# A change to a kernel

A Trainium2 kernel in raw Bass. Each change is traced through the code before it is run; then its result is given, and at the end why.

## The inputs

From the reference program:

~~~python
D_MODEL = 1024
BATCH = 1
SEQ = 256
DEPTH = 2
D_MIX = D_MODEL
HEAD_DIM = 64
A_HEADS = 4
A_WIDTH = A_HEADS * HEAD_DIM
A_CHUNK = 128
B_HEADS = 8
B_DK = 64
B_DV = 64
B_WIDTH = B_HEADS * B_DV
B_CONV = 4
B_CHUNK = 64
C_HEADS = 4
C_DK = 32
C_DV = 64
C_KEY = C_HEADS * C_DK
C_WIDTH = C_HEADS * C_DV
C_RANK = 16
C_TAU = 16.0
C_CHUNK = 64
D_FF = 2816
ALPHA = (2.0 * DEPTH) ** 0.25
BETA_INIT = (8.0 * DEPTH) ** -0.25
EPS = 1e-5
SPLITS = (A_WIDTH, A_WIDTH,
          3 * B_WIDTH, B_WIDTH, B_HEADS, B_HEADS,
          C_KEY, C_KEY, C_WIDTH, C_WIDTH, C_RANK)
D_IN = sum(SPLITS)
DEPTH_2 = 1
MIX_WIDTH = D_MODEL
A_WIDTH_2 = MIX_WIDTH // 2
B_WIDTH_2 = MIX_WIDTH - A_WIDTH_2
A_HEADS_2 = A_WIDTH_2 // HEAD_DIM
B_HEADS_2 = B_WIDTH_2 // (2 * HEAD_DIM)
DIL_PATTERNS = ((128, 1), (512, 4), (2048, 16))
BAND_BLOCK = 128
Q_BLOCK = 128
N_EXPERTS = 32
TOP_K = 4
D_FF_2 = D_MODEL
SWIGLU_LIMIT = 7.0
SWIGLU_ALPHA = 1.702
MOE_BLOCK = 128
RMS_EPS = 1e-6
def setup_inputs(seed=0):
    out = dict(first_inputs(seed))
    for name, value in second_inputs(seed + 1).items():
        if name != "x":
            out[name + "_2"] = value
    return out
def setup_inputs(seed=0):
    import zlib
    import numpy as np
    out = dict(_drawn_inputs(seed))
    spreads = {}
    factors = {'sgu_ln_g': 5.6,
     'sgu_ln_b': 8.0,
     'gla_gate_up': 2.705,
     'gla_gate_b': 5.015,
     'gla_norm_g': 2.787,
     'norm1_g_2': 3.433,
     'a_q_norm_g_2': 8.0,
     'a_k_norm_g_2': 8.0,
     'b_q_norm_g_2': 6.852,
     'b_k_norm_g_2': 6.672,
     'lambda_q1_2': 62.232,
     'lambda_k1_2': 200.0,
     'lambda_q2_2': 3.185,
     'diff_norm_g_2': 4.298,
     'b_router_2': 17.279,
     'b_gate_up_2': 38.856,
     'b_down_2': 48.944,
     'norm2_g_2': 2.814}
    for name, (base, spread) in spreads.items():
        noise = np.random.default_rng([zlib.crc32(name.encode()), seed]).standard_normal(out[name].shape)
        drawn = base * np.exp(spread * noise) if base else spread * noise
        out[name] = jnp.asarray(drawn.astype(out[name].dtype))
    for name, factor in factors.items():
        out[name] = (out[name] * factor).astype(out[name].dtype)
    return out
~~~

## The kernel

This version passes the check below. Parts that the changes do not touch are left out, as marked.

~~~python
import math
from contextlib import ExitStack
import concourse.bass as bass
from concourse import mybir
F32 = mybir.dt.float32
ALU = mybir.AluOpType
ACT = mybir.ActivationFunctionType
AX = mybir.AxisListType.X
P = 128
RING = 6
EXTRA, APART = 6, 18
SLOT = 2048
# ... lines 13 to 28 left out
class Chain:
    def __init__(self, engine, sem):
        self.engine, self.sem, self.n = engine, sem, 0
    def __call__(self, ins):
        self.n += 1
        ins.then_inc(self.sem, 1)
        self.engine.wait_ge(self.sem, self.n)
# ... lines 36 to 49 left out
class Chip:
    def __init__(self, nc, D, T):
# ... lines 52 to 58 left out
        self.psum = nc.alloc_psum_tensor("banks", [P, 8, 512], F32)
# ... lines 60 to 76 left out
        self.pick = w.take(5)
# ... lines 78 to 86 left out
        *self.full, self.used = semaphores(nc, "ring", RING + 1)
# ... lines 88 to 90 left out
        self.once = semaphores(nc, "once", EXTRA)
    def slot(self, n):
        return n % RING
    def arrived(self, pe, n):
        pe.wait_ge(self.full[self.slot(n)], 16 * (n // RING + 1))
    def issue(self, sp, loads, lo, hi):
        for n in range(lo, min(hi, len(loads))):
            if n >= RING:
                sp.wait_ge(self.used, n - RING + 1)
            src = loads[n]
            dst = self.ring[:, self.slot(n), 0:src.shape[1] * src.shape[2]]
            sp.dma_start(dst.rearrange("p (a b) -> p a b", a=src.shape[1]), src)\
              .then_inc(self.full[self.slot(n)], 16)
# ... lines 104 to 149 left out
def post_norm(chip, s, gamma_beta, y_done, skip, eps, free_bank, between):
    nc, D = chip.nc, chip.D
    H = D // 2
# ... lines 153 to 158 left out
    def vector(dve, chain):
        def sum_of(tt, h):
            a = 32 * tt
            dve.wait_ge(*y_done[2 * tt + h])
            part = tmp[:, tt, h * H:h * H + H]
# ... lines 164 to 238 left out
def ffn_phase(chip, s, spent, l, loads, base, F, FT, gamma_beta, skip, room, b_ada, rows_before, mod_before, on_gpsimd=None, columns=()):
# ... lines 240 to 244 left out
    down_rows = w.take(2 * 2 * SLOT).rearrange("p (b s n) -> p b s n", b=2, s=2)
# ... lines 246 to 248 left out
    psum = chip.psum
# ... lines 250 to 269 left out
    def sum_ada(pe):
        pe.wait_ge(chip.used, base + load_ada(ADA_ROWS - 1) + 1)
# ... lines 272 to 274 left out
    n_sync, n_vector, n_tensor, n_scalar = post_norm(chip, s, gamma_beta, [(s["down"], STEPS + i) for i in range(2 * NT)],
                                                     skip, chip.eps[:, 1:2], TURN, sum_ada)
    with nc.Block() as block:
# ... lines 278 to 294 left out
        def _(pe):
# ... lines 296 to 305 left out
            def gate_up(ft, tt):
                if tt == 0:
                    pe.wait_ge(chip.used, base + load_gu(ft) + 2)
                pe.wait_ge(s["hidden"], NT * (ft - 1) + tt + 1)
                n = 0
                for k in range(KD):
                    for xp, wp in PASSES:
                        rows = pairs[:, ft % 2, wp, :, :].rearrange("p q (k n) -> p q k n", k=KD)[:, :, k, :]
                        m = nc.tensor.matmul(psum[:, GU + tt, :], x_parts[:, xp, k, tt * P:tt * P + P], rows,
                                             start=(n == 0), stop=(n == 3 * KD - 1))
                        n += 1
                m.then_inc(s[f"gu{tt}"], 1)
            def turn(ft):
                pe.wait_ge(s["hidden"], NT * ft + NT)
                if ft >= 2:
                    pe.wait_ge(s["hidden_low"], ft - 1)
                for tt in range(NT):
                    for c in range(C):
                        j = tt * C + c
                        m = nc.tensor.transpose(psum[:, TURN + ft % 2, j * P:j * P + P],
                                                hidden[:, tt, c * P:c * P + P], chip.ident)
                m.then_inc(s["turned"], 1)
# ... lines 328 to 337 left out
            def down(ft):
                pe.wait_ge(s["hidden_low"], ft + 1)
                pe.wait_ge(chip.used, base + load_y(ft) + 1)
                last = ft == STEPS - 1
                if last:
                    for tt in range(NT):
                        for h in range(2):
                            for step in (ft - 1, ft) if tt and h else (ft,):
                                for c in range(C):
                                    for hp, wp in PASSES:
                                        m = product(step, tt, c, hp, wp, h)
                            m.then_inc(s["down"], 1)
                    return
                for tt in range(NT if ft + 2 < STEPS else 1):
                    for c in range(C):
                        for hp, wp in PASSES:
                            for h in range(2):
                                m = product(ft, tt, c, hp, wp, h)
                m.then_inc(s["down"], 1)
# ... lines 357 to 369 left out
        def _(pool):
            pool.sem_clear(spent)
            pool.wait_ge(chip.used, base + 2)
# ... lines 373 to 378 left out
        def _(act):
            def lead(i):
                chip.arrived(act, base + i)
                nc.scalar.copy(split_place(i)[0], chip.ring[:, chip.slot(base + i), :]).then_inc(s["lead"], 1)
# ... lines 383 to 391 left out
            for ft in range(STEPS):
                silu(ft, 1)
                tiles = of_step(ft)
                early = 1 if ft == 0 else len(tiles)
                for i in tiles[:early]:
                    if i == load_y(ft + 1) and ft:
                        act.wait_ge(s["down"], ft)
# ... lines 399 to 401 left out
                act.wait_ge(s["turned"], ft + 1)
                if ft >= 2:
                    act.wait_ge(s["down"], ft - 1)
# ... lines 405 to 410 left out
        def _(dve):
            chain = Chain(dve, s["chain"])
            tt_op = nc.vector.tensor_tensor
            def low(i):
                dve.wait_ge(s["lead"], split_done[i] + 1)
                a, b = split_place(i)
                tt_op(b, chip.ring[:, chip.slot(base + i), :], a.bitcast(F32), ALU.subtract).then_inc(chip.used, 1)
            def ada(k):
# ... lines 419 to 422 left out
                dve.wait_ge(chip.used, n)
                nc.vector.scalar_tensor_tensor(ada_acc, chip.ring[:, chip.slot(n), 0:ADA_BLOCK], chip.cs[:, k:k + 1],
                                               ada_acc, ALU.mult, ALU.add).then_inc(chip.used, 1)
            def product(ft, tt):
                dve.wait_ge(s["gate"], NT * ft + tt + 1)
                if ft:
                    dve.wait_ge(s["turned"], ft)
# ... lines 430 to 434 left out
            tt_op(x_parts[:, 1, :, :], chip.xT, x_parts[:, 0, :, :].bitcast(F32), ALU.subtract).then_inc(chip.used, 2)
# ... lines 436 to 438 left out
            for ft in range(STEPS):
                product(ft, 1)
                tiles = of_step(ft)
# ... lines 442 to 446 left out
                dve.wait_ge(s["turned"], ft + 1)
# ... lines 448 to 460 left out
def masks(chip, pool, chain):
# ... lines 462 to 484 left out
    full = chip.gla_own[:, 0:P]
# ... lines 486 to 502 left out
def constants(chip, s, x_in, c_in, loads):
    nc, NT = chip.nc, chip.NT
    c_rows = chip.norm_gb[0:8, 0, 0:P]
    with nc.Block() as block:
# ... lines 507 to 524 left out
        def _(pe):
            pe.wait_ge(s["x"], 16)
            pe.wait_ge(s["ident"], 1)
            for tt in range(NT):
                for k in range(chip.KD):
                    m = nc.tensor.transpose(chip.psum[:, 2 * tt + k // 4, (k % 4) * P:(k % 4) * P + P],
                                            chip.x[:, tt, k * P:k * P + P], chip.ident)
                    if k % 4 == 3:
                        m.then_inc(s["turned"], 1)
            pe.wait_ge(s["c"], 16)
            nc.tensor.transpose(chip.psum[:, 4, 0:8], c_rows, chip.ident[0:8, 0:8]).then_inc(s["turned"], 1)
# ... lines 536 to 539 left out
        def _(act):
            for tt in range(NT):
                act.wait_ge(s["turned"], 2 * tt + 1)
                nc.scalar.copy(*block_of(tt, 0))
            act.wait_ge(s["turned"], 5)
            nc.scalar.activation(chip.cs, chip.psum[:, 4, 0:8], ACT.Silu)
        @block.vector
        def _(dve):
            for tt in range(NT):
                dve.wait_ge(s["turned"], 2 * tt + 2)
# ... lines 550 to 554 left out
A_W, B_W, C_K, C_V = 256, 512, 128, 256
# ... lines 556 to 562 left out
H_A, H_Z, H_M = 0, 512, 1024
H_COL = {M0: H_M, M0 + MT: H_M + MT, 0: H_A, Z0: H_Z}
BETA, DECAY, CQ, CK, CV, CR, CG = (H_M + v for v in (0, 8, 16, 144, 272, 528, 784))
# ... lines 566 to 581 left out
def mix_phase(chip, s, spent, l, loads, base, par, gamma_beta, skip, room, rows_before, mod_before):
    nc, D, KD, NT = chip.nc, chip.D, chip.KD, chip.NT
    psum, ident = chip.psum, chip.ident
# ... lines 585 to 629 left out
    gate_up, gate_b, glowT = w.take(P), w.take(P), take3(NT, P)
    sp, spa, lg = take3(NT, 136), take3(NT, 136), take3(NT, 136)
# ... lines 632 to 646 left out
    with nc.Block() as block:
# ... lines 648 to 691 left out
        def _(pe):
            mm = nc.tensor.matmul
            def unit(n, k0=0, k1=KD):
# ... lines 695 to 714 left out
                if k1 == KD:
                    m.then_inc(*((s["unit"], 1) if half == 0 else (chip.used, 2)))
# ... lines 717 to 746 left out
            def cumulate():
                pe.wait_ge(s["lg"], 1)
                for tt in range(NT):
                    bank = psum[:, 7 - tt, :]
# ... lines 751 to 906 left out
            def output(tt, j):
# ... lines 908 to 916 left out
                part = chip.ring[:, chip.slot(n), :].rearrange("p (c n) -> p c n", c=2)
# ... lines 918 to 923 left out
                if tt:
                    m.then_inc(chip.used, 1)
# ... lines 926 to 985 left out
        def _(act):
            copy, func = nc.scalar.copy, nc.scalar.activation
            def evac(n):
                t, half = divmod(n, 2)
                kind, c0, cols = WIN_TILES[t]
                act.wait_ge(*((s["unit"], t + 1) if half == 0 else (chip.used, base + 2 * t + 2)))
# ... lines 992 to 997 left out
            def silu(t):
                act.wait_ge(s["conv"], t + 1)
                part = conv[:, 4 * t:4 * t + 4, :]
                func(part, part, ACT.Silu).then_inc(s["silu"], 1)
# ... lines 1002 to 1028 left out
            part = h[:, :, CR:CR + 256]
            func(part, part, ACT.Silu).then_inc(s["silu_cr"], 1)
# ... lines 1031 to 1067 left out
            for q in range(1, LEVELS + 1):
# ... lines 1069 to 1076 left out
                if q == 1:
                    act.wait_ge(s["evac"], 12)
                    part = h[:, :, 0:2 * A_W]
                    func(part, part, ACT.Gelu_apprx_tanh).then_inc(s["gelu"], 1)
# ... lines 1081 to 1097 left out
            part = h[:, :, H_Z:H_Z + 512]
            func(part, part, ACT.Silu).then_inc(s["silu_z"], 1)
# ... lines 1100 to 1112 left out
        def _(dve):
# ... lines 1114 to 1135 left out
            def take_back(t, bank):
                for n in (2 * t, 2 * t + 1):
                    dve.wait_ge(s["back"], n + 1)
                    cp(qkv[:, n % 2, 512 * t:512 * t + 512], psum[:, bank + n % 2, :]).then_inc(s["tok"], 1)
# ... lines 1140 to 1193 left out
            def spatial_gate():
                dve.wait_ge(s["sgu_mm"], 1)
                for i in range(4):
                    part = h[:, :, 64 * i:64 * i + 64]
# ... lines 1198 to 1232 left out
            turned = psum[:, 6, :].rearrange("p (t a n) -> p t a n", t=NT, a=2)
# ... lines 1234 to 1273 left out
            for tt in range(NT):
                part = oc[:, tt, :, :]
# ... lines 1276 to 1345 left out
HD = 64
# ... lines 1347 to 1349 left out
NE, TOP = 32, 4
# ... lines 1351 to 1363 left out
        self.gate2 = w.take(chip.D)
# ... lines 1365 to 1376 left out
def down_quad(w_down, e, j):
    return w_down[0:1, ds1(e), 4 * j * P:4 * j * P + 4 * P, :].rearrange("a e (p c) n -> (a e p) (c n)", p=P)
def down_pair(w_down, e, k):
    j, c = divmod(k, 2)
    return down_quad(w_down, e, j)[:, c * SLOT:c * SLOT + SLOT]
FREE_EARLY = 3
def once_rows(w_gate_up, w_down, i):
    return down_pair(w_down, APART - 1, i) if i < 4 else gate_up_rows(w_gate_up, APART + 1, i - 4)
# ... lines 1385 to 1392 left out
class AttendRoom:
    def __init__(self, chip, parts, later, words, routed):
# ... lines 1395 to 1407 left out
        self.away, self.count, self.far = (w.take(WIDE) for _ in range(3))
# ... lines 1409 to 1420 left out
        self.ones, self.before = w.take(P), w.take(P)
# ... lines 1422 to 1426 left out
        self.once = [last, acc, words[:, 2 * SLOT:3 * SLOT], later[:, 0:SLOT],
# ... lines 1428 to 1432 left out
def attend_phase(chip, s, spent, routed, room, par, loads, base, n_project, b_down, mod_row, w_gate_up, b_gate_up, w_down, rows_before):
    nc, D, KD, NT = chip.nc, chip.D, chip.KD, chip.NT
    psum, ident = chip.psum, chip.ident
# ... lines 1436 to 1445 left out
    halves = [slice(64 * c, 64 * c + 64) for c in range(2)]
# ... lines 1447 to 1458 left out
    with nc.Block() as block:
        @block.sync
        def _(sp):
            row = lambda v: v[0:1, :].to_broadcast([P, v.shape[1]])
            column = lambda v: v.rearrange("a (k p) -> p (a k)", p=P)
            small = [(room.dg, row(diff_g)), (room.br, row(b_router)),
                     (room.wr, w_router[0:1, :, :].rearrange("a (k p) e -> p (a k) e", p=P)),
                     (routed.gate2, mod_row[0:1, 5 * D:6 * D].to_broadcast([P, D]))]
            small += [(lam4[:, i, :], row(v)) for i, v in enumerate((lq1, lk1, lq2, lk2))]
            thin = [(room.gains[r, i:i + 1], v[0:1, :].rearrange("a d -> d a")) for i, v in enumerate((a_q, a_k, b_q, b_k))
                    for r in halves]
# ... lines 1470 to 1495 left out
            for i in range(FREE_EARLY):
                if i == FREE_EARLY - 1:
                    sp.wait_ge(s["mixT"], 1 + STEPS)
                sp.dma_start(room.once[i], once_rows(w_gate_up, w_down, i)).then_inc(chip.once[i], 16)
            sp.wait_ge(s["mod"], 64)
        @block.gpsimd
        def _(pool):
# ... lines 1503 to 1511 left out
            chain(nc.gpsimd.memset(room.count, 1.0))
            chain(sel(out=room.count[:, P:2 * P], in_=room.count[:, P:2 * P], compare_op=ALU.is_ge, fill=0.0, base=0,
                      pattern=[[1, P]], channel_multiplier=-1))
            pool.wait_ge(s["count"], 1)
            for m, fill in ((room.count, 0.0), (room.far, FAR)):
# ... lines 1517 to 1533 left out
        def _(pe):
# ... lines 1535 to 1545 left out
            def unit(u):
                t, part = divmod(u, 4)
                pe.wait_ge(s["low"], u + 1)
                if part == 0 and t >= 2:
                    pe.wait_ge(s["evac"], t - 1)
                first = True
                for j in range(2):
                    k = 2 * part + j
                    if t == 0:
                        pe.wait_ge(s["x_low"], k + 1)
                    for tt in range(NT):
                        for xp, wp in PASSES:
# ... lines 1558 to 1560 left out
                            if first and u % 2:
                                m.then_inc(chip.used, 1)
                            first = False
                m.then_inc(s["split_used"], 1)
            def turn_heads(n):
# ... lines 1566 to 1568 left out
                bank = (4, 6, 0, 2)[n]
                for tt in range(NT):
                    for g in range(4):
                        m = nc.tensor.transpose(psum[:, bank + tt, g * P:g * P + P], heads(n)[:, tt, g * P:g * P + P], ident)
                m.then_inc(s["heads_turned"], 1)
            def score(n):
# ... lines 1575 to 1582 left out
                for tt, (a, b) in enumerate(PIECES):
                    for c in range(2):
                        r = halves[c]
# ... lines 1586 to 1623 left out
            def output(k, tts=(0, 1)):
# ... lines 1625 to 1628 left out
                part = chip.ring[:, chip.slot(n), :].rearrange("p (c n) -> p c n", c=2)
                for tt in tts:
                    for half in range(2):
                        m = mm(psum[:, 2 * tt + half, :], chip.xT[:, k, tt * P:tt * P + P],
                               part[:, k % 2, half * 512:half * 512 + 512], start=(k == 0), stop=(k == KD - 1))
                    if tt == 0 and k == KD - 1:
                        m.then_inc(s["mixed"], 1)
                if k % 2 and tts[-1] == 1:
                    m.then_inc(chip.used, 1)
# ... lines 1638 to 1735 left out
        def _(act):
            copy, func = nc.scalar.copy, nc.scalar.activation
            def lead(u):
# ... lines 1739 to 1742 left out
                copy(split[:, u % 4, 0, :], chip.ring[:, chip.slot(base + u // 2), 1024 * (u % 2):1024 * (u % 2) + 1024])\
# ... lines 1744 to 1747 left out
            def evac(t):
                act.wait_ge(s["split_used"], 4 * t + 4)
                bank = 2 * (t % 2)
                copy(proj[:, :, 512 * t:512 * t + 512], psum[:, bank:bank + 2, :]).then_inc(s["evac"], 1)
# ... lines 1752 to 1759 left out
            def take_keys(kind):
                act.wait_ge(s["heads_turned"], 2 * kind + 2)
                bank = (6, 2)[kind]
                copy(kT[kind].rearrange("p g (t n) -> p t g n", t=NT),
                     psum[:, bank:bank + 2, :].rearrange("p t (g n) -> p t g n", g=4)).then_inc(s["k_T"], 1)
            def exps(n):
                act.wait_ge(s["t_max"], n + 1)
                for c in range(2):
                    for tt, (a, b) in enumerate(PIECES):
                        i = 2 * c + tt
                        part = t_buf[:, n % 2, c, a:b]
                        m = func(part, part, ACT.Exp, scale=ATT_SCALE, bias=peak(n)[:, i:i + 1],
# ... lines 1772 to 1844 left out
            copy(chip.bias_table[halves[0], :], bias_raw[halves[0], :]).then_inc(s["bias_lead"], 1)
            act.wait_ge(s["bias_lead"], 1)
            copy(chip.bias_low[halves[1], :], bias_raw[halves[1], :]).then_inc(s["bias_lead"], 1)
# ... lines 1848 to 1892 left out
        def _(dve):
# ... lines 1894 to 1896 left out
            def low(u):
                dve.wait_ge(s["lead"], u + 1)
                tt_op(split[:, u % 4, 1, :], chip.ring[:, chip.slot(base + u // 2), 1024 * (u % 2):1024 * (u % 2) + 1024],
# ... lines 1900 to 1911 left out
            def count_hits(bits):
                chain(ts(room.dmask, room.distance, bits, None, ALU.bitwise_and))
                chain(ts(room.hit, room.dmask, 0, None, ALU.is_equal))
                m = tt_op(room.count, room.count, room.hit, ALU.add)
                if bits == 3:
                    chain(m)
                else:
                    m.then_inc(s["count"], 1)
# ... lines 1920 to 1933 left out
            def finish_count():
                dve.wait_ge(s["ln_out"], 1)
                chain(ts(room.count, room.count, 0.0, FAR, ALU.is_equal, ALU.mult))
                chain(stt(room.count, room.hit, 1 / ATT_SCALE, room.count, ALU.mult, ALU.add))
# ... lines 1938 to 1944 left out
            def norm_heads(n):
# ... lines 1946 to 1948 left out
                for tt in range(NT):
                    part = heads(n)[:, tt, :].rearrange("p (h d) -> p h d", d=HD)
                    m = tt_op(part, part, each_col(rstd[:, 8 * tt:8 * tt + 8], HD), ALU.mult)
                m.then_inc(s["normed"], 1)
            def take_queries(kind):
                dve.wait_ge(s["heads_turned"], 2 * kind + 1)
                bank = (4, 0)[kind]
                for tt in range(NT):
                    m = ts(qT[kind][:, :, tt * P:tt * P + P], psum[:, bank + tt, :].rearrange("p (g n) -> p g n", g=4),
                           room.gains[:, 2 * kind:2 * kind + 1], None, ALU.mult)
                m.then_inc(s["q_T"], 1)
            def soft(n):
# ... lines 1961 to 1971 left out
                if kind == 0:
                    chain(tt_op(t, t, each_block(room.count, 2), ALU.add))
# ... lines 1974 to 1976 left out
            def weigh(n):
                dve.wait_ge(s["exp"], n + 1)
                part, e = sums(n), t_buf[:, n % 2, :, :]
                chain(recip(part, part))
                chain(ts(part[:, 2:4], part[:, 2:4], st[:, 24:25], None, ALU.mult))
                for tt, (a, b) in enumerate(PIECES):
                    m = ts(e[:, 0, a:b], e[:, 0, a:b], part[:, tt:tt + 1], None, ALU.mult)
                chain(m)
                for tt, (a, b) in enumerate(PIECES):
                    m = stt(e[:, 0, a:b], e[:, 1, a:b], part[:, 2 + tt:3 + tt], e[:, 0, a:b], ALU.mult, ALU.add)
# ... lines 1987 to 2046 left out
            ts(room.hit, room.count, 1.0, None, ALU.max).then_inc(s["ln_in"], 1)
# ... lines 2048 to 2097 left out
            tt_op(chip.bias_table[halves[1], :], bias_raw[halves[1], :], chip.bias_low[halves[1], :].bitcast(F32), ALU.subtract)
# ... lines 2099 to 2101 left out
            for tt in range(NT):
                dve.wait_ge(*((s["mixed"], 1) if tt == 0 else (chip.used, OUT + N_OUT)))
# ... lines 2104 to 2154 left out
            dve.wait_ge(s["r_exp"], 1)
            chain(tt_op(routed.gates, routed.gates, routed.chosen[:, :, 0:NE], ALU.mult))
            chain(red(st[:, 12:14], routed.gates, AX, ALU.add))
            chain(recip(st[:, 12:14], st[:, 12:14]))
            tt_op(routed.gates, routed.gates, each_col(st[:, 12:14], NE), ALU.mult).then_inc(s["gates"], 1)
            dve.wait_ge(s["tables_turned"], 1)
            cp(room.gatesT[0:NE, :], psum[0:NE, 7, 0:chip.T]).then_inc(s["gatesT"], 1)
ROUTED_WORDS = 3450
LOADS = 12
# ... lines 2164 to 2170 stand in the diff
def first_experts_loads(w_gate_up):
    return [gate_up_rows(w_gate_up, 0, k).unsqueeze(1) for k in range(RING)]
D_EXPERT = 1024
HALF = D_EXPERT // 2
EXPERT_WORDS = 2 * CAP + 256 + 256 + 3 * HALF + 2 * 8 * CAP + HALF + 3
LATE_WORDS = 2048 + 256 + 1 + 4 * 1024 + 256 + NE + 1 + 6 * SLOT + 2 * P
class ExpertRoom:
    def __init__(self, chip, words, attend):
        self.double, self.more, self.once = attend.double, attend.more, attend.once
# ... lines 2180 to 2182 left out
        self.pick, self.halves, self.rows = chip.bias_pick, chip.bias_halves, chip.bias_rows
# ... lines 2184 to 2187 left out
        self.xeT, self.actT = take3(8, CAP), take3(8, CAP)
        self.ye = self.xe = w.take(HALF)
class LateRoom:
    def __init__(self, chip, words):
# ... lines 2192 to 2196 left out
        self.gate, self.up, self.ye = (w.take(1024) for _ in range(3))
        self.selT = w.take(256).rearrange("p (t n) -> p t n", t=2)
        self.places = w.take(2 * P).rearrange("p (a n) -> p a n", a=2)
        self.xeT, self.actT = chip.xT[:, :, 0:P], chip.xT[:, :, P:2 * P]
        rest = w.take(6 * SLOT).rearrange("p (s n) -> p s n", s=6)
        self.rows = [chip.ring[:, i, :] for i in range(6)] + [rest[:, i, :] for i in range(6)]
def store(chip, sp, routed, out, tt, done):
    sp.dma_start(out[0:1, tt * P:tt * P + P, :].rearrange("b p d -> (b p) d"), routed.acc[:, tt, :]).then_inc(done, 16)
AHEAD = 2
class Passed:
    def __init__(self):
        self.tiles = 0
def experts_phase(chip, s, spent, base, routed, room, gatesT, b_down, w_gate_up, b_gate_up, w_down, out):
    nc, D, KD, NT = chip.nc, chip.D, chip.KD, chip.NT
    psum, ident = chip.psum, chip.ident
    G8, D4 = KD, KD // 2
    LAST = NE - 1
    first_turn = lambda e: isinstance(e, int) and e == 0
    CYCLE = 2 * RING
    assert LOADS == CYCLE and CYCLE - G8 == D4
    def number(e, j):
        return j if first_turn(e) else G8 + LOADS * (e - 1) + j
    def taken(e, j):
        return base + j if first_turn(e) else e * LOADS + (base + j - D4)
    apart = number(APART, G8)
    passed = Passed()
    def once(e, j):
        return number(e, j) - apart if isinstance(e, int) and apart <= number(e, j) < apart + EXTRA else None
    def in_cycle(e, j):
        if isinstance(e, int):
            n = number(e, j)
            turn, p = divmod(n if n < apart else n - EXTRA, CYCLE)
            return p, 0, turn
        beyond, p = divmod(G8 + j - passed.tiles, CYCLE)
        return p, e, beyond - 1
    def slot(e, j):
        i = once(e, j)
        if i is not None:
            return room.once[i]
        p = in_cycle(e, j)[0]
        return chip.ring[:, chip.slot(base + p), :] if p < RING else room.more[p - RING]
    def full(e, j):
        i = once(e, j)
        if i is not None:
            return chip.once[i]
        p = in_cycle(e, j)[0]
        return chip.full[chip.slot(base + p)] if p < RING else chip.more[p - RING]
    def filled(e, j):
        if once(e, j) is not None:
            return 16
        p, turn, beyond = in_cycle(e, j)
# ... lines 2248 to 2254 stand in the diff
            return room.double[(p - RING) // 2]
# ... lines 2256 to 2262 stand in the diff
            return full(e, j), filled(e, j)
        return full(e, j - j % 2), filled(e, j - j % 2)
    def emptied(e, j):
        if not isinstance(e, int):
            return taken(e, j - CYCLE + 1)
        n = number(e, j) - CYCLE
        if n + CYCLE >= apart:
            n -= EXTRA
        return base + (n if n < apart else n + EXTRA) + 1
    halves = [slice(CAP * h, CAP * h + CAP) for h in range(2)]
    with nc.Block() as block:
        @block.sync
        def _(sp):
            down_rows = lambda e, k: down_pair(w_down, e, k)
            def load(e, j, src):
                if not isinstance(e, int) or number(e, j) >= CYCLE:
                    sp.wait_ge(chip.used, emptied(e, j))
                sp.dma_start(slot(e, j), src).then_inc(full(e, j), 16)
            def load_both(e, j, src):
                sp.wait_ge(chip.used, emptied(e, j + 1))
                sp.dma_start(both(e, j), src).then_inc(full(e, j), 16)
            def turn(e):
                if not isinstance(e, int):
                    j0 = 0
                else:
                    j0 = D4 // 2 if e == 1 else (EXTRA - D4) // 2 if e == APART + 1 else 0
                for j in range(j0, G8 // 2):
# ... lines 2290 to 2297 stand in the diff
            passed.tiles = 0
            with sp.Fori(2, APART) as e:
                turn(e)
# ... lines 2301 to 2310 stand in the diff
            store(chip, sp, routed, out, 1, chip.stored)
        @block.gpsimd
        def _(pool):
            pool.sem_clear(spent)
        @block.tensor
        def _(pe):
            mm = nc.tensor.matmul
            def gate_up(e, tiles, between=None):
                pe.wait_ge(s["xe"], e + 1)
                reach(pe, s["gu_read"], e)
                if tiles[0] == 0:
                    pe.wait_ge(s["picked"], e + 1)
                    for g, bank in enumerate((GATE_BANK, UP_BANK)):
                        mm(psum[:, bank, :], room.pick, room.bias[:, g, :],
                           start=True, stop=True)
                for k in tiles:
                    pe.wait_ge(*landed(e, k))
                    rows = slot(e, k)
                    for bank, c0 in ((GATE_BANK, 0), (UP_BANK, D_EXPERT)):
                        for h in range(2):
                            m = mm(psum[halves[h], bank, :], room.xeT[:, k, :],
                                   rows[:, c0 + h * HALF:c0 + h * HALF + HALF], start=False, stop=True,
                                   skip_group_check=True)
# ... lines 2334 to 2352 stand in the diff
                for tt in range(NT):
                    m = nc.tensor.transpose(psum[:, SHARED_BANK, tt * P:tt * P + P], room.back[:, tt, :], ident)
                m.then_inc(s["back_turned"], 1)
            def gather(e):
                pe.wait_ge(s["sel"], e + 2)
                for tt in range(NT):
                    for h in range(2):
                        m = mm(psum[halves[h], Y_BANK, :], room.sel[:, tt, :], routed.h2[:, tt, h * HALF:h * HALF + HALF],
                               start=(tt == 0), stop=(tt == NT - 1))
                m.then_inc(s["gathered"], 1)
            def turn_rows(e):
                pe.wait_ge(s["rows_out"], e + 2)
                reach(pe, s["back_out"], e)
                for c in range(4):
                    m = nc.tensor.transpose(psum[:, SHARED_BANK, c * P:c * P + P], room.xe[:, c * P:c * P + P], ident)
                m.then_inc(s["rows_turned"], 1)
            def middle(e):
                if not first_turn(e):
                    turn_back(e)
# ... lines 2372 to 2378 stand in the diff
                m.then_inc(s["turned"], 1)
            def scatter(e):
                pe.wait_ge(s["ye"], e)
                pe.wait_ge(s["back_out"], e)
                for tt in range(NT):
                    for h in range(2):
                        m = mm(psum[:, ACC + 2 * tt + h, :], room.scatterT[halves[h], tt, :], room.ye[halves[h], :],
                               start=False, stop=True, skip_group_check=True)
                    if tt == 0 and isinstance(e, int) and e == NE:
                        m.then_inc(s["scat_first"], 1)
                m.then_inc(s["scat"], 1)
            def add_bias():
                pe.wait_ge(s["down_bias"], 1)
                for tt in range(NT):
                    for h in range(2):
                        c = slice(h * 512, h * 512 + 512)
                        mm(psum[:, ACC + 2 * tt + h, :], gatesT[0:NE, tt * P:tt * P + P], b_down[0:NE, c],
                           start=False, stop=True, skip_group_check=True)
            def turn(e):
                gate_up(e, range(AHEAD if isinstance(e, int) and e == 1 else 0, G8), lambda: middle(e))
                turn_rows(e)
                down(e, G8)
                turn_hidden(e)
                scatter(e)
            fill(chip, Y_BANK, 2)
            gather(-1)
            turn_rows(-1)
            gate_up(0, range(G8), lambda: middle(0))
            turn_rows(0)
            gate_up(1, range(AHEAD))
            turn_hidden(0)
            turn(1)
            passed.tiles = 0
            with pe.Fori(2, APART) as e:
                turn(e)
            add_bias()
# ... lines 2415 to 2424 stand in the diff
            copy = nc.scalar.copy
            def take_back(e):
                act.wait_ge(s["back_turned"], e)
                reach(act, s["scat"], e - 1)
                copy(room.scatterT.rearrange("p t n -> p (t n)"), psum[:, SHARED_BANK, 0:NT * P])\
                    .then_inc(s["back_out"], 1)
            def take_rows(e):
                act.wait_ge(s["gathered"], e + 2)
                copy(room.xe, psum[:, Y_BANK, :]).then_inc(s["rows_out"], 1)
            def take_gathered(e):
                act.wait_ge(s["rows_turned"], e + 2)
                copy(room.xeT.rearrange("p (h c) n -> p c h n", h=2),
                     psum[:, SHARED_BANK, :].rearrange("p (c h n) -> p c h n", c=4, h=2)).then_inc(s["xe"], 1)
# ... lines 2438 to 2440 left out
            def take_hidden(e):
                act.wait_ge(s["turned"], e + 1)
                copy(room.actT.rearrange("p (h c) n -> p c h n", h=2),
                     psum[:, SHARED_BANK, :].rearrange("p (c h n) -> p c h n", c=4, h=2)).then_inc(s["act"], 1)
            take_rows(-1)
            take_gathered(-1)
            take_rows(0)
            take_gathered(0)
            sigmoid(0)
            take_hidden(0)
            with act.Fori(1, NE - 1) as e:
                take_back(e)
                take_rows(e)
                take_gathered(e)
# ... lines 2455 to 2462 stand in the diff
            act.wait_ge(s["scat_first"], 1)
            copy(routed.acc[:, 0, 0:512], psum[:, 0, :]).then_inc(s["first_rows"], 1)
            act.wait_ge(s["scat"], NE)
            copy(routed.acc[:, 1, 0:512], psum[:, 2, :]).then_inc(s["last_rows"], 1)
        @block.vector
        def _(dve):
            tt_op, ts, stt = nc.vector.tensor_tensor, nc.vector.tensor_scalar, nc.vector.scalar_tensor_tensor
            def select(e):
                reach(dve, s["gathered"], e + 1)
# ... lines 2472 to 2475 left out
            def select_back(e):
                reach(dve, s["back_turned"], e - 1)
                for tt in range(NT):
                    m = ts(room.back[:, tt, :].rearrange("p (h n) -> p h n", h=2),
                           each_block(routed.iota[:, 0:CAP], 2), routed.place[:, tt, ds1(e - 1)],
                           routed.gates[:, tt, ds1(e - 1)], ALU.is_equal, ALU.mult)
                m.then_inc(s["back"], 1)
            def pick(e):
                ts(room.pick, room.halves, room.rows[:, ds1(e)], None, ALU.mult).then_inc(s["picked"], 1)
            def activate(e):
                dve.wait_ge(chip.used, taken(e, G8))
# ... lines 2487 to 2493 stand in the diff
                dve.wait_ge(s["gated"], e + 1)
# ... lines 2495 to 2504 stand in the diff
                nc.vector.tensor_copy(routed.lengths, routed.counts)
                nc.vector.tensor_reduce(routed.longest, routed.counts, AX, ALU.max).then_inc(s["tables"], 1)
                dve.wait_ge(s["tables"], 1)
            gate2 = routed.gate2[:, 0:HALF]
            pick(0)
            select(-1)
# ... lines 2511 to 2523 stand in the diff
            nc.vector.tensor_copy(routed.acc[:, 1, 512:1024], psum[:, 3, :]).then_inc(s["last_rows"], 1)
LATE = ("chain l_gate l_added l_stored l_sel l_gathered l_xeT l_bias_row l_bias l_rows l_gu l_summed l_capped l_sig l_gated l_hidden l_turned "
        "l_actT l_down l_ye l_selT l_scat")
def late_round(chip, s, routed, room, w_gate_up, b_gate_up, w_down, e, half, gate2_row, out):
    nc, D, KD, NT = chip.nc, chip.D, chip.KD, chip.NT
    psum, ident, rows = chip.psum, chip.ident, room.rows
    flat = lambda b, n: psum[:, b:b + n, :].rearrange("p b n -> p (b n)")
    with nc.Block() as block:
        @block.sync
        def _(sp):
            sp.wait_ge(chip.stored, 16 * NT)
            sp.dma_start(routed.gate2, gate2_row.to_broadcast([P, D])).then_inc(s["l_gate"], 16)
# ... lines 2536 to 2539 left out
            for k in range(KD // 2):
                sp.dma_start(rows[KD + k].rearrange("p (c n) -> p c n", c=2),
                             w_down[0:1, ds1(e), 2 * k * P:2 * k * P + 2 * P, :]
# ... lines 2543 to 2552 left out
        def _(pe):
# ... lines 2554 to 2577 left out
            for k in range(KD):
                for b in range(2):
                    m = mm(psum[:, b, :], room.actT[:, k, :],
# ... lines 2581 to 2585 left out
            for tt in range(NT):
                for b in range(2):
                    m = mm(psum[:, 2 + 2 * tt + b, :], room.selT[:, tt, :], room.ye[:, b * 512:b * 512 + 512],
# ... lines 2589 to 2591 left out
        def _(act):
# ... lines 2593 to 2602 left out
            for b in range(2):
                m = copy(room.actT[:, 4 * b:4 * b + 4, :], psum[:, 6 + b, :].rearrange("p (k n) -> p k n", k=4))
            m.then_inc(s["l_actT"], 1)
            act.wait_ge(s["l_down"], 1)
            copy(room.ye, flat(0, 2)).then_inc(s["l_ye"], 1)
        @block.vector
        def _(dve):
# ... lines 2610 to 2630 left out
            for tt in range(NT):
                acc = routed.acc[:, tt, :]
                chain(stt(room.up, flat(2 + 2 * tt, 2), routed.gates[:, tt, ds1(e)], routed.gate2, ALU.mult, ALU.mult))
                tt_op(acc, acc, room.up, ALU.add).then_inc(s["l_added"], 1)
                dve.wait_ge(s["l_added"], tt + 1)
def late_experts(chip, s, routed, room, w_gate_up, b_gate_up, w_down, gate2_row, out):
    nc = chip.nc
    longest = nc.values_load(routed.longest[0:1, 0:1], min_val=0, max_val=chip.T)
    with nc.If(longest > CAP):
        with nc.Fori(0, NE) as e:
            length = nc.values_load(routed.lengths[0:1, ds1(e)], min_val=0, max_val=chip.T)
            with nc.If(length > CAP):
                with nc.Fori(0, 2) as half:
                    late_round(chip, s, routed, room, w_gate_up, b_gate_up, w_down, e, half, gate2_row, out)
# ... lines 2645 to 2649 left out
def second_half(chip, s_attend, s_first, s_late, routed, par, loads, base, n_project, mod_row, w_gate_up, b_gate_up, w_down, b_down, out, rows_before):
    nc = chip.nc
    with nc.sbuf_tensor("attend_words", [P, ATTEND_WORDS], F32) as words:
        with nc.sbuf_tensor("attend_parts", [P, PARTS_WORDS], F32R) as parts:
            pass
        with nc.sbuf_tensor("attend_later", [P, PARTS_WORDS], F32) as later:
            room = AttendRoom(chip, parts, later, words, routed)
            attend_phase(chip, s_attend, s_first.span(), routed, room, par, loads, base, n_project, b_down, mod_row, w_gate_up, b_gate_up, w_down, rows_before)
            experts_phase(chip, s_first, s_late.span(), base + n_project + N_OUT, routed, ExpertRoom(chip, words, room), room.gatesT, room.b_down,
                          w_gate_up, b_gate_up, w_down, out)
    with nc.sbuf_tensor("late_room", [P, LATE_WORDS], F32) as words:
        late_experts(chip, s_late, routed, LateRoom(chip, words), w_gate_up, b_gate_up, w_down, mod_row[0:1, 5 * chip.D:6 * chip.D], out)
FFN_STEP = 256
WIDE_SET, SLIM_SET = 100, 30
START = "chain ident x c turned"
# ... lines 2665 to 2668 left out
def build(nc, a, out):
# ... lines 2670 to 2672 left out
    chip = Chip(nc, D, T)
# ... lines 2674 to 2690 left out
    for l in range(DEPTH):
        def ffn(i, on_gpsimd=None, columns=()):
            n = 2 * l + i
            block = slice(n * ADA_BLOCK, (n + 1) * ADA_BLOCK)
# ... lines 2695 to 2706 left out
        ffn(1, columns=[(chip.modT[:, i, :], v) for i, v in enumerate((a["norm1_g_2"][0:1, :], mod_row[0:1, D:2 * D],
# ... lines 2708 to 2731 left out
~~~

## The check

Each version is built for the chip and then run in the instruction-level simulator with its race detector on. The run must end, and the outputs must be finite and agree with the reference within bounds. A version can fail by a data race, a semaphore race, a deadlock, NaN or inf, wrong values, a read of memory that it has not written, or a refusal by the build. The simulator fills memory that was never written with NaN and refuses most reads of bytes that still belong to an earlier tile.

## Change 1, to the kernel above

~~~diff
--- before.py
+++ after.py
@@ -2164,7 +2164,7 @@
 CAP = 64
 ACC, GATE_BANK, UP_BANK, Y_BANK, SHARED_BANK = 0, 4, 5, 6, 7
 EXPERTS = ("picked gu_read g_ready sig gated hidden sel back back_turned back_out gathered rows_out rows_turned xe "
-           "turned act ye scat down_bias tables scat_first first_rows last_rows")
+           "turned act ye scat last_half down_bias tables scat_first first_rows last_rows")
 def reach(eng, sem, value):
     if not isinstance(value, int) or value > 0:
         eng.wait_ge(sem, value)
@@ -2248,7 +2248,9 @@
         first = 16 * ((base + p) // RING + 1) if p < RING else 16
         return first + 16 * beyond if isinstance(e, int) else turn * 16 + (first + 16 * beyond)
     def alone(e, j):
-        return once(e, j) is not None or isinstance(e, int) and (e == NE or number(e, j) < CYCLE)
+        return once(e, j) is not None or isinstance(e, int) and (number(e, j) < CYCLE or last_tiles(e, j))
+    def last_tiles(e, j):
+        return isinstance(e, int) and number(e, j) >= number(LAST, G8 + 2)
     def both(e, j):
         p = in_cycle(e, j)[0]
         if p >= RING:
@@ -2256,7 +2258,7 @@
         i = chip.slot(base + p)
         return chip.ring[:, i:i + 2, :].rearrange("p s n -> p (s n)")
     def landed(e, j):
-        if alone(e, j) and isinstance(e, int) and e == NE and j % 2:
+        if last_tiles(e, j) and j % 2:
             p = in_cycle(e, j)[0]
             return full(e, j), 16 * ((base + p) // RING + 2) if p < RING else 32
         if alone(e, j):
@@ -2290,8 +2292,12 @@
                     load_both(e, 2 * j, gate_up_pair(w_gate_up, e, j))
                 if isinstance(e, int) and e == APART:
                     return
-                for j in range(D4 // 2):
-                    load_both(e, G8 + 2 * j, down_quad(w_down, e - 1, j))
+                load_both(e, G8, down_quad(w_down, e - 1, 0))
+                if isinstance(e, int) and e == LAST:
+                    for j in range(2, D4):
+                        load(LAST, G8 + j, down_rows(LAST - 1, j))
+                else:
+                    load_both(e, G8 + 2, down_quad(w_down, e - 1, 1))
             for i in range(FREE_EARLY, EXTRA):
                 sp.dma_start(room.once[i], once_rows(w_gate_up, w_down, i)).then_inc(chip.once[i], 16)
             turn(1)
@@ -2301,10 +2307,15 @@
             for e in range(APART, APART + 3):
                 turn(e)
             passed.tiles = EXTRA
-            with sp.Fori(APART + 3, NE) as e:
+            with sp.Fori(APART + 3, LAST) as e:
                 turn(e)
-            for k in range(D4):
+            turn(LAST)
+            for k in range(D4 - 1):
                 load(NE, k, down_rows(LAST, k))
+            sp.wait_ge(chip.used, emptied(NE, D4 - 1))
+            for c, sem in enumerate((full(NE, D4 - 1), s["last_half"])):
+                part = slice(c * D_EXPERT, c * D_EXPERT + D_EXPERT)
+                sp.dma_start(slot(NE, D4 - 1)[:, part], down_rows(LAST, D4 - 1)[:, part]).then_inc(sem, 16)
             sp.wait_ge(s["first_rows"], 2)
             store(chip, sp, routed, out, 0, chip.stored)
             sp.wait_ge(s["last_rows"], 2)
@@ -2334,19 +2345,24 @@
                     m.then_inc(chip.used, 1)
                     if k == 3 and between:
                         between()
-            def down(e, j0):
-                pe.wait_ge(s["act"], e)
-                reach(pe, s["ye"], e - 1)
-                for i in range(D4):
+            def down(e, j0, tiles=range(D4), bank=Y_BANK):
+                if tiles[0] == 0:
+                    pe.wait_ge(s["act"], e)
+                    reach(pe, s["ye"], e - 1 if bank == Y_BANK else 0)
+                for i in tiles:
                     pe.wait_ge(*landed(e, j0 + i))
                     rows = slot(e, j0 + i)
                     for c in range(2):
                         k = 2 * i + c
+                        if in_halves(e, i) and c == 1:
+                            pe.wait_ge(s["last_half"], 16)
                         for h in range(2):
-                            m = mm(psum[halves[h], Y_BANK, :], room.actT[:, k, :],
+                            m = mm(psum[halves[h], bank, :], room.actT[:, k, :],
                                    rows[:, c * D_EXPERT + h * HALF:c * D_EXPERT + h * HALF + HALF],
                                    start=(k == 0), stop=(k == KD - 1))
                     m.then_inc(chip.used, 1)
+            def in_halves(e, i):
+                return isinstance(e, int) and e == NE and i == D4 - 1
             def turn_back(e):
                 pe.wait_ge(s["back"], e)
                 pe.wait_ge(s["act"], e)
@@ -2372,7 +2388,10 @@
                 gather(e)
             def turn_hidden(e):
                 pe.wait_ge(s["hidden"], e + 1)
-                pe.wait_ge(s["xe"], e + 2)
+                if isinstance(e, int) and e == LAST:
+                    pe.wait_ge(s["back_out"], LAST)
+                else:
+                    pe.wait_ge(s["xe"], e + 2)
                 for c in range(4):
                     m = nc.tensor.transpose(psum[:, SHARED_BANK, c * P:c * P + P],
                                             room.sig[:, c * P:c * P + P], ident)
@@ -2415,10 +2434,15 @@
             for e in range(APART, APART + 2):
                 turn(e)
             passed.tiles = EXTRA
-            with pe.Fori(APART + 2, NE) as e:
+            with pe.Fori(APART + 2, LAST) as e:
                 turn(e)
+            gate_up(LAST, range(G8), lambda: turn_back(LAST))
+            down(LAST, G8)
+            turn_hidden(LAST)
+            down(NE, 0, (0, 1), GATE_BANK)
+            scatter(LAST)
             turn_back(NE)
-            down(NE, 0)
+            down(NE, 0, (2, 3), GATE_BANK)
             scatter(NE)
         @block.scalar
         def _(act):
@@ -2455,8 +2479,6 @@
                 sigmoid(e)
                 take_hidden(e)
             take_back(LAST)
-            take_rows(LAST)
-            take_gathered(LAST)
             sigmoid(LAST)
             take_hidden(LAST)
             take_back(NE)
@@ -2487,7 +2509,8 @@
                 reach(dve, s["turned"], e)
                 ts(room.gate, psum[:, GATE_BANK, :], 7.0, None, ALU.min).then_inc(s["g_ready"], 1)
                 ts(room.up, psum[:, UP_BANK, :], 7.0, -7.0, ALU.min, ALU.max).then_inc(s["gu_read"], 1)
-                pick(e + 1)
+                if not (isinstance(e, int) and e == LAST):
+                    pick(e + 1)
                 dve.wait_ge(s["gu_read"], e + 1)
                 dve.wait_ge(s["sig"], e + 1)
                 tt_op(room.gate, room.gate, room.sig, ALU.mult).then_inc(s["gated"], 1)
@@ -2495,10 +2518,10 @@
                 by_row = lambda v: v.rearrange("p (n c) -> p c n", c=4)
                 stt(room.sig.rearrange("p (c n) -> p c n", c=4), by_row(room.up), 1.0, by_row(room.gate),
                     ALU.add, ALU.mult).then_inc(s["hidden"], 1)
-            def take_down(e, done):
+            def take_down(e, done, bank=Y_BANK):
                 dve.wait_ge(chip.used, done)
                 reach(dve, s["scat"], e - 1)
-                tt_op(room.ye, psum[:, Y_BANK, :], gate2, ALU.mult).then_inc(s["ye"], 1)
+                tt_op(room.ye, psum[:, bank, :], gate2, ALU.mult).then_inc(s["ye"], 1)
             def tables():
                 tt_op(b_down[0:NE, :], b_down[0:NE, :], routed.gate2[0:NE, :], ALU.mult).then_inc(s["down_bias"], 1)
                 nc.vector.tensor_copy(routed.gate2[halves[1], 0:HALF], routed.gate2[halves[1], HALF:2 * HALF])
@@ -2511,13 +2534,16 @@
             select(0)
             tables()
             activate(0)
-            with dve.Fori(1, NE) as e:
+            with dve.Fori(1, LAST) as e:
                 select_back(e)
                 select(e)
                 activate(e)
                 take_down(e, taken(e, LOADS))
+            select_back(LAST)
+            activate(LAST)
+            take_down(LAST, taken(LAST, LOADS))
             select_back(NE)
-            take_down(NE, taken(NE, D4))
+            take_down(NE, taken(NE, D4), GATE_BANK)
             dve.wait_ge(s["scat_first"], 1)
             nc.vector.tensor_copy(routed.acc[:, 0, 512:1024], psum[:, 1, :]).then_inc(s["first_rows"], 1)
             dve.wait_ge(s["scat"], NE)
~~~

### Trace

1. Hunks in order.
 - EXPERTS gains `last_half`.
 - `alone` and the new `last_tiles` cover load numbers from `number(LAST, G8 + 2)`; `landed` uses them.
 - SP `turn`: for LAST, down tiles 2 and 3 of expert 30 load singly.
 - SP tail: the Fori ends at LAST, `turn(LAST)` is unrolled, and tile (NE,3) is split into two DMAs.
 - PE `down` gains `tiles` and `bank`, with a mid-tile wait.
 - `turn_hidden(LAST)` waits on `back_out` instead of `xe`.
 - PE tail: LAST is unrolled, with no `gather` or `turn_rows`; down(NE) goes to GATE_BANK in two parts around `scatter(LAST)`.
 - ACT drops `take_rows(LAST)` and `take_gathered(LAST)`.
 - DVE: `pick(32)` and `select(31)` are gone, and `take_down` takes a bank.

2. Load numbers. `number(e,j) = 8 + 12(e-1) + j`, so (31,10) = 378, (31,11) = 379 and (NE,0..3) = 380..383. `apart = number(18,8)` = 220. `in_cycle` subtracts 6: 372..377, which is turn 31 with p = 0..5, all ring slots. A middle trip, (31,0): 368 - 6 = 362, turn 30, p 2. The register form of the old loop gives divmod(8+0-6, 12) = (0, 2) and turn e-1 = 30, so unrolling LAST agrees with it.

3. Do the odd semaphores reach the awaited value? `load_both` increments only `full` of the even tile. An odd p in the ring gets its turn-0 single load (16*((base+p)//RING+1) in all), then nothing until the last tile. The last loads of p = 1, 3, 5 are (31,11), (32,1) and (32,3), each adding 16 once. `landed` awaits `16 * ((base + p) // RING + 2)`, exactly that. The even p = 0, 2, 4 get 16 every turn; `filled` gives first + 16*31, which matches 31 later turns. The once loads sit on other semaphores.

4. Are the slots free before the new loads? (31,10): 366, minus 6 is 360, at least 220, so 366 again and the wait is base+367. The former occupant is position 360, number 366 = (30,10), whose `used` increment makes base+367. (31,11) waits base+368. (NE,0) waits base+369, the occupant being (31,0). (NE,3) waits base+372, the occupant being (31,3). Both halves follow that one wait on SP. PE consumes in number order 368..383, so the counts hold.

5. Split tile. Half c covers columns c*1024 up to (c+1)*1024, and `down` reads `rows[:, c * D_EXPERT + h * HALF...]`. For c = 0 the wait is `full`; for c = 1 it is `pe.wait_ge(s["last_half"], 16)`. Each DMA has its own semaphore and the full 16 is awaited; the Trainium skill's DMA page says only the full 16 means all data landed. Names now number 24, under the SLIM_SET of 30; how sets are allotted is left out.

6. Is expert data right? `load(LAST, G8 + j, down_rows(LAST - 1, j))` for j = 2, 3 gives quad 1, halves 0 and 1, the same content as the old quad. (31,8) is still paired: 370, p 10, number 376 < 378, so `landed(31,9)` uses (31,8)'s semaphore.

7. Counts after the removals. PE gathers e = -1..30, 32 times; sel comes from select(-1), select(0), 1..30 = 32, and `gather(30)` needs 32. ACT's take_rows and take_gathered run -1..30, so `xe` = 32, and `gate_up(31)` needs 32. pick runs 0..31 = 32, and `picked` needs 32. turned: turn_hidden(0..31) = 32, and take_hidden(31) needs 32. scat: turns 1..30, LAST and NE = 32, as the final `scat` wait asks. Nothing waits for a thirty-third.

8. SHARED_BANK with the `xe` wait gone from turn_hidden(31). The last row read is take_gathered(30), whose xe = 32 was already awaited at `gate_up(31)`. Then turn_back(31) writes the bank and take_back(31) reads it, raising `back_out` to 31 (30 from the loop, one more). `pe.wait_ge(s["back_out"], LAST)` covers it. turn_back(32) then waits act >= 32, which take_hidden(31) supplies after reading.

9. GATE_BANK as the target of down(NE). Readers of expert 31's gate are DVE's `ts(room.gate, psum[:, GATE_BANK...` and whatever the unprinted `sigmoid` reads. PE waited hidden >= 32, and that stt comes after DVE waited `gu_read`, `sig` and `gated`, so both readers are finished. `reach(pe, s["ye"], 0)` adds nothing and nothing is needed, as no take_down has read this bank. start=True falls at k = 0 on each 64-partition half, two quadrants apiece, so neither half clears the other's bits. Scatter and transposes between the parts use banks 0-3 and 7.

10. Is Y_BANK safe? down(31) waits ye >= 30, so take_down(30) has read the bank, and gather(30) was copied out before turn_rows(30). take_down(31) reads it at used >= base + 31*12 + 8 = base+380, four tiles after 376. take_down(NE) waits base+384, after tiles 380..383, and reads GATE_BANK.

11. actT, ye and scatterT. take_hidden(31) overwrites actT after turned 32, issued behind down(31) on PE; the Trainium skill's tensor page says matmuls complete in program order. down(NE) waits act >= 32. ye shares bytes with xe: take_down(31) waits scat >= 30, later on PE than turn_rows(30); with take_rows(31) gone nothing else writes there. take_down(NE) waits scat >= 31. take_back(32) also waits scat >= 31 before rewriting scatterT, so scatter(31) has read its operands.

12. Could the tail circle? gate_up(31) after k = 3 waits back 31; DVE's select_back(31) precedes activate(31) and needs only back_turned 30. ACT take_back(31) needs back_turned 31 and scat 30, both done, then sigmoid and take_hidden. PE: down(31), turn_hidden(31) on hidden 32 and back_out 31, down(NE) tiles 0-1 on act 32, scatter(31) on ye 31, which needs only used 380. DVE then does select_back(32), PE turn_back(32), tiles 2-3, and scatter(32) on back_out 32 and ye 32. SP's last wait is base+372, reached in gate_up(31). Every wait has an earlier supplier.

13. Names: `in_halves` and `last_tiles` are defined before their first call; register `e` makes the isinstance tests false, so loops keep the old path.

14. Weighing: no fault was found. The riskiest new access is down(NE) writing GATE_BANK before scatter(31); `pe.wait_ge(s["hidden"], e + 1)` with the act wait closes it. The unseen lines include `sigmoid` and semaphore allotment. The forecast is that it passes.

Verdict before the run: it passes the check (chance of passing: 91 in 100).

### Result

The version passed the check. It also gave the right result on a Trainium2 chip.

## Why change 1 passed

A near version failed with a semaphore race:

~~~text
SemaphoreRace: PE (I-12117) waits for semaphore $105 ring5 >= 608, which can be met by SP (I-11416) (incremented it to 608) and also by SP (I-11417) (incremented it to 624): on hardware the wait may pass after either.
~~~

From that version to this one:

~~~diff
--- before.py
+++ after.py
@@ -2165,5 +2165,5 @@
 ACC, GATE_BANK, UP_BANK, Y_BANK, SHARED_BANK = 0, 4, 5, 6, 7
 EXPERTS = ("picked gu_read g_ready sig gated hidden sel back back_turned back_out gathered rows_out rows_turned xe "
-           "turned act ye scat down_bias tables scat_first first_rows last_rows")
+           "turned act ye scat last_half down_bias tables scat_first first_rows last_rows")
 def reach(eng, sem, value):
     if not isinstance(value, int) or value > 0:
@@ -2314,7 +2314,7 @@
                 load(NE, k, down_rows(LAST, k))
             sp.wait_ge(chip.used, emptied(NE, D4 - 1))
-            for c in range(2):
+            for c, sem in enumerate((full(NE, D4 - 1), s["last_half"])):
                 part = slice(c * D_EXPERT, c * D_EXPERT + D_EXPERT)
-                sp.dma_start(slot(NE, D4 - 1)[:, part], down_rows(LAST, D4 - 1)[:, part]).then_inc(full(NE, D4 - 1), 16)
+                sp.dma_start(slot(NE, D4 - 1)[:, part], down_rows(LAST, D4 - 1)[:, part]).then_inc(sem, 16)
             sp.wait_ge(s["first_rows"], 2)
             store(chip, sp, routed, out, 0, chip.stored)
@@ -2351,11 +2351,10 @@
                     reach(pe, s["ye"], e - 1 if bank == Y_BANK else 0)
                 for i in tiles:
-                    sem, count = landed(e, j0 + i)
-                    pe.wait_ge(sem, count)
+                    pe.wait_ge(*landed(e, j0 + i))
                     rows = slot(e, j0 + i)
                     for c in range(2):
                         k = 2 * i + c
                         if in_halves(e, i) and c == 1:
-                            pe.wait_ge(sem, count + 16)
+                            pe.wait_ge(s["last_half"], 16)
                         for h in range(2):
                             m = mm(psum[halves[h], bank, :], room.actT[:, k, :],
~~~

The easiest place to break is the last down tile, `slot(NE, D4 - 1)`, now filled by two DMAs issued with no wait between them. PE must know which half has landed before each group of matmuls.

In the near version both DMAs incremented `full(NE, D4 - 1)`. PE waited `count`, then `count + 16`, on that one semaphore. The message names it: ring5 >= 608 can be met by I-11416 (to 608) or by I-11417 (to 624). So passing the first wait did not show that the first half was there.

The rule is in the message, and the Trainium skill's DMA page gives the reason: up to 16 engines add their increments independently, so two DMAs in flight on one semaphore can fill each other's count.

Here the first half increments `full(NE, D4 - 1)` and the second `s["last_half"]`. One DMA alone can supply each awaited 16: `landed` gives `16 * ((base + p) // RING + 2)` for p = 5, and `pe.wait_ge(s["last_half"], 16)` precedes the c = 1 reads of columns from 1024.

The other new risk, `down(NE, ...)` writing GATE_BANK, is closed by `pe.wait_ge(s["hidden"], e + 1)` and the act wait. The version also gave the right result on a chip.

The trace in hindsight. Step 5 decided it: it tied each half to its own DMA and its own semaphore, exactly what the near version lacked.

Step 12 holds two false phrases. "SP's last wait is base+372" is the last wait on `used`; SP later waits `s["first_rows"]` and `s["last_rows"]` at 2. "ye 31, which needs only used 380": `take_down(LAST, ...)` needs used base+380 and also scat 30. Neither opens a cycle, since scatter(30) and the final copies have suppliers earlier in the order.

Steps 5 and 9 rested partly on unprinted lines, semaphore allotment and `sigmoid`; the pass settles both doubts for the checker, and the chip's right result agrees.

To carry over. When one tile's load is split into two DMAs that may be in flight together, and one half is to be read before both have landed, check that each has its own semaphore and that the reader waits on the one belonging to the half it reads; successive thresholds on a shared count do not tell the halves apart.
